# A change to a kernel

A Trainium2 kernel in raw Bass for eight cores. Each change is traced through the code before it is run; then its result is given, and at the end why.

## The inputs

From the reference program:

~~~python
D_MODEL = 2048
BATCH = 4
SEQ = 2048
DEPTH = 1
N_META = 16
D_MIX = D_MODEL
D_LRU = D_MIX // 2
D_CONF = D_MIX - D_LRU
LRU_HEADS = 16
LRU_HEAD_DIM = D_LRU // LRU_HEADS
LRU_CONV_WIDTH = 4
CONF_KERNEL = 31
LRU_C = 8.0
EPS = 1e-6
IN_COLS = 2 * D_LRU + 3 * D_CONF
def setup_inputs(seed: int = 0) -> dict:
    key = jax.random.key(seed)
    ks = jax.random.split(key, 24)
    f32 = jnp.float32
    n = lambda k, shape, s: jax.random.normal(k, shape, f32) * s
    x = n(ks[0], (BATCH, SEQ, D_MODEL), 1.0)
    meta_tokens = n(ks[1], (N_META, D_MODEL), 1.0)
    pre_norm_w = 1.0 + n(ks[2], (DEPTH, D_MODEL), 0.02)
    post_norm_w = 1.0 + n(ks[3], (DEPTH, D_MODEL), 0.02)
    w_in = n(ks[4], (DEPTH, D_MODEL, IN_COLS), D_MODEL ** -0.5)
    b_in = n(ks[5], (DEPTH, IN_COLS), 0.01)
    lru_conv_w = n(ks[6], (DEPTH, LRU_CONV_WIDTH, D_LRU), LRU_CONV_WIDTH ** -0.5)
    lru_conv_b = n(ks[7], (DEPTH, D_LRU), 0.01)
    w_gate_a = n(ks[8], (DEPTH, LRU_HEADS, LRU_HEAD_DIM, LRU_HEAD_DIM), LRU_HEAD_DIM ** -0.5)
    b_gate_a = n(ks[9], (DEPTH, D_LRU), 0.01)
    w_gate_x = n(ks[10], (DEPTH, LRU_HEADS, LRU_HEAD_DIM, LRU_HEAD_DIM), LRU_HEAD_DIM ** -0.5)
    b_gate_x = n(ks[11], (DEPTH, D_LRU), 0.01)
    a_c = jax.random.uniform(ks[12], (DEPTH, D_LRU), f32, 0.9, 0.999)
    a0 = a_c ** (1.0 / LRU_C)
    lru_lambda = jnp.log(a0) - jnp.log1p(-a0)
    conf_dw_w = n(ks[13], (DEPTH, CONF_KERNEL, D_CONF), CONF_KERNEL ** -0.5)
    conf_dw_b = n(ks[14], (DEPTH, D_CONF), 0.01)
    conf_ln_w = 1.0 + n(ks[15], (DEPTH, D_CONF), 0.02)
    conf_ln_b = n(ks[16], (DEPTH, D_CONF), 0.01)
    conf_pw_w = n(ks[17], (DEPTH, D_CONF, D_CONF), D_CONF ** -0.5)
    conf_pw_b = n(ks[18], (DEPTH, D_CONF), 0.01)
    w_out = n(ks[19], (DEPTH, D_MIX, D_MODEL), D_MIX ** -0.5)
    return {
        "x": x, "meta_tokens": meta_tokens,
        "pre_norm_w": pre_norm_w, "post_norm_w": post_norm_w,
        "w_in": w_in, "b_in": b_in,
        "lru_conv_w": lru_conv_w, "lru_conv_b": lru_conv_b,
        "w_gate_a": w_gate_a, "b_gate_a": b_gate_a,
        "w_gate_x": w_gate_x, "b_gate_x": b_gate_x,
        "lru_lambda": lru_lambda,
        "conf_dw_w": conf_dw_w, "conf_dw_b": conf_dw_b,
        "conf_ln_w": conf_ln_w, "conf_ln_b": conf_ln_b,
        "conf_pw_w": conf_pw_w, "conf_pw_b": conf_pw_b,
        "w_out": w_out,
    }
~~~

## The kernel

This version passes the check below. Parts that the changes do not touch are left out, as marked.

~~~python
import contextlib
import numpy as np
import concourse.bass as bass
import concourse.mybir as mybir
from concourse.bass_utils import run_bass_kernel_spmd
F32 = mybir.dt.float32
BF16 = mybir.dt.bfloat16
I32 = mybir.dt.int32
ALU = mybir.AluOpType
AF = mybir.ActivationFunctionType
AX = mybir.AxisListType
D = 2048
DC = 1024
# ... lines 14 to 16 left out
KT = 16
NWIN = 6
NQ = 8
PT = [(0, 348), (348, 346), (694, 346)]
OT = [(0, 512), (512, 512)]
GC_BANK = [0, 1, 2, 5]
# ... lines 23 to 42 stand in the diff
    return (1, h) if j == 2 else (j - 1, h)
def u_bank(j, h):
    if j < 2:
        return {(0, 0): 0, (1, 0): 2, (0, 1): 4, (1, 1): 0}[(j, h)]
    return 0 if h == 1 else 2
def chain_n(own, j, t):
    return 5 * j + (3 if own else 0) + t + 1
CHAIN = []
for _s in range(9):
    if _s > 0:
        CHAIN += [("cv", True, _s - 1, 0), ("cv", True, _s - 1, 1), ("r", True, _s - 1, 0), ("i", True, _s - 1, 0),
                  ("r", True, _s - 1, 1), ("i", True, _s - 1, 1)]
    if _s < 8:
        CHAIN += [("cv", False, _s, 0), ("cv", False, _s, 1), ("cv", False, _s, 2), ("r", False, _s, 0),
# ... lines 57 to 67 stand in the diff
    if n < 0:
        return {-3: (S.a_ub, u_n(7, 1)), -2: (S.v_v, u_n(7, 1)), -1: (S.a_ub, u_n(7, 0))}[n]
    j, i = n // 7, n % 7
    if i < 3:
        return S.v_xp, 3 * j + i + 1
    if i < 5:
        return S.a_g, 2 * j + i - 2
    return S.v_xo, 2 * j + i - 4
def win_q(kind, j):
    return {"ub": 2 * j, "ua": 2 * j + 1, "x": 16 + 2 * j, "g": 17 + 2 * j, "gc": 32 + j}[kind]
WIN_COL = ([c for j in range(8) for c in (24 + j, 16 + j)] + [c for j in range(8) for c in (j, 8 + j)]
           + list(range(32, 40)))
def win_free(S, q):
    if q < 16:
        return (S.t_ubh if q % 2 == 0 else S.t_uah), q // 2 + 1
    if q < 32:
        return (S.t_xo if q % 2 == 0 else S.t_g), 2 * ((q - 16) // 2) + 2
    return S.t_gc, 2 * (q - 32) + 2
def build_program():
    nc = bass.Bass("TRN2", target_bir_lowering=False)
    def din(name, shape):
        return nc.dram_tensor(name, list(shape), F32, kind="ExternalInput").ap()
# ... lines 90 to 94 left out
    pw_d = din("pw_w", (DC, DC))
# ... lines 96 to 101 left out
    out_d = nc.dram_tensor("out", [TO, D], F32, kind="ExternalOutput").ap()
    vd_d = nc.dram_tensor("vd", [DC, NQ, 132], BF16, kind="Internal").ap()
# ... lines 104 to 120 left out
    with stack:
        S = Sems()
# ... lines 123 to 128 left out
        def place(name, dims, dt, off=None):
            n = int(np.prod(dims)) * (2 if dt == BF16 else 4)
            if off is None:
                off = at[0]
                at[0] = off + (n + 31) // 32 * 32
            assert off % 4 == 0 and off + n <= SB_BYTES, (name, off, n)
            t = nc.alloc_sbuf_tensor_at(name, [128] + list(dims), dt, offset=base + off)
            return t.ap()
        vecs = place("vecs", (512,), F32)
        ident = place("ident", (128,), BF16)
        onesblk = place("onesblk", (128,), BF16)
        MU = place("mu", (128,), F32)
# ... lines 141 to 148 stand in the diff
        iota_g = place("iota_g", (128,), F32, cb0 + 1536)
        iota_h = place("iota_h", (128,), F32, cb0 + 2048)
        row1 = place("row1", (128,), F32, cb0 + 2560)
        wg0 = at[0]
        wga = place("wga", (8, 128), BF16)
# ... lines 154 to 159 left out
        HNT = place("hnt", (KT, TO), BF16)
        hntp0 = at[0]
        HNTP = place("hntp", (KT, TP), BF16)
        win0 = at[0]
        WIN = [place("win%d" % i, (KT, 128), BF16) for i in range(NWIN)]
# ... lines 165 to 177 left out
        XL = [place("xl%d" % i, (2080,), BF16) for i in range(2)]
# ... lines 179 to 196 left out
        PW = [place("pw%d" % i, (DC,), BF16, hntp0 + 16384 + i * 2048) for i in range(8)]
        ST = place("st", (8, NQ, 128), BF16, dg0)
        TT = [place("tt0", (NQ, 8, 16), BF16, dg0 + 16384), place("tt1", (NQ, 8, 16), BF16, to0 + 12288)]
        WHOME = ([wx0, cb0, dg40, dg40 + 4096, wg0]
                 + [win0 + (win_q("gc", m) % NWIN) * 4096 for m in range(2, 7)] + [cv0 + m * 4096 for m in range(6)])
        XE = [place("xe%d" % i, (D,), F32, hnt0 + i * 16384) for i in range(2)]
        OUTT = [place("outt%d" % i, (D,), F32, hnt0 + 8192 + i * 16384) for i in range(2)]
        NPOST = place("npost", (D,), F32, tp0)
        JK2 = place("jk2", (512,), BF16, to0 + 8192)
        WOUT = [place("wout%d" % i, (D,), BF16, WHOME[i]) for i in range(16)]
        PSB = [nc.alloc_psum_tensor("ps%d" % b, [128, 512], F32).ap() for b in range(8)]
        PST = [PSB[b].bitcast(BF16).rearrange("p (a b) -> p a b", a=8) for b in range(8)]
# ... lines 209 to 218 left out
        ORS = [vcol("osq", 7 * i + 6) for i in range(8)]
# ... lines 220 to 225 left out
        d_xe = [S.d_xe0, S.d_xe1]
        d_out = [S.d_out0, S.d_out1]
# ... lines 228 to 231 left out
        TB = 6
# ... lines 233 to 241 left out
        def _(e):
            def transposes(i):
# ... lines 244 to 246 left out
                else:
                    e.wait_ge(S.a_tr, i)
                    e.wait_ge(S.v_tr, i)
                n = rows(i)
                for k in range(KT):
                    ins = e.transpose(out=PST[TB + k // 8][:, k % 8, 0:n],
                                      in_=HNB[i % 3][0:n, k * 128:(k + 1) * 128], identity=ident[0:n, 0:n])
                ins.then_inc(S.t_tr, 1)
            def win_wait(q):
                e.wait_ge(d_win[q % NWIN], 16 * (q // NWIN + 1))
            def proj(q, out, rhs, k0=0, k1=KT):
                for k in range(k0, k1):
                    ins = e.matmul(out, lhsT=WIN[q % NWIN][:, k, :], rhs=rhs(k), start=(k == 0), stop=(k == KT - 1))
                return ins
            def glu_part(kind, j, i, n=1):
                e.wait_ge(S.a_tr, i + n)
                e.wait_ge(S.v_tr, i + n)
                h, o = i // 4, 128 * (i % 4)
                if i == 4 and j == 1:
                    e.wait_ge(S.a_ub if kind == "ub" else S.v_v, u_n(0, 0))
                q = win_q(kind, j)
                win_wait(q)
                ins = proj(q, PSB[u_bank(j, h) + (kind == "ua")][:, o:o + 128 * n],
                           lambda k: HNT[:, k, 128 * i:128 * (i + n)])
                if (i + n) % 4 == 0:
                    ins.then_inc(S.t_ub if kind == "ub" else S.t_ua, 1)
            def ub(j, h):
                e.wait_ge(S.a_ub, u_n(*u_before(j, h)))
                win_wait(win_q("ub", j))
                proj(win_q("ub", j), PSB[u_bank(j, h)], lambda k: HNT[:, k, 512 * h:512 * h + 512]).then_inc(S.t_ub, 1)
            def ua(j, h):
                e.wait_ge(S.v_v, u_n(*u_before(j, h)))
                win_wait(win_q("ua", j))
                proj(win_q("ua", j), PSB[u_bank(j, h) + 1], lambda k: HNT[:, k, 512 * h:512 * h + 512]).then_inc(S.t_ua, 1)
            def halo(j):
                e.wait_ge(S.a_tr, 9)
                e.wait_ge(S.v_tr, 9)
                if j > 0:
                    e.wait_ge(S.a_ubh, j)
                else:
                    e.wait_ge(S.a_ub, u_n(0, 1))
                proj(win_q("ub", j), PSB[4][:, 0:32], lambda k: HNTP[:, k, 1008:1040]).then_inc(S.t_ubh, 1)
                if j > 0:
                    e.wait_ge(S.v_vh, j)
                else:
                    e.wait_ge(S.v_v, u_n(0, 1))
                proj(win_q("ua", j), PSB[5][:, 0:32], lambda k: HNTP[:, k, 1008:1040]).then_inc(S.t_uah, 1)
            e.wait_ge(S.d_npre, 16)
            e.wait_ge(S.v_row, 1)
            for b in range(4):
                e.matmul(PSB[b], lhsT=row1[0:1, :], rhs=NROW[0:1, 512 * b:512 * b + 512], start=True,
                         stop=True).then_inc(S.t_np, 1)
            transposes(0)
            glu_part("ub", 0, 0)
            glu_part("ua", 0, 0)
            transposes(1)
            glu_part("ub", 0, 1)
            glu_part("ua", 0, 1)
            glu_part("ub", 1, 0, 2)
            transposes(2)
            glu_part("ub", 0, 2)
            glu_part("ua", 0, 2)
            transposes(3)
            glu_part("ub", 1, 2)
            glu_part("ua", 1, 0, 3)
# ... lines 312 to 317 stand in the diff
            halo(0)
# ... lines 319 to 326 stand in the diff
                ua(j, 1)
                if T_AT[j][1] is not None:
                    transposes(T_AT[j][1])
                halo(j)
            def slot_bank(n):
                sem, v = slot_free(S, n - 3)
                e.wait_ge(sem, v)
                return PSB[n % 3]
            def xp(j, t, k0=0, k1=KT):
                c0, n = PT[t]
                g = 7 * j + t
                bank = slot_bank(g) if k0 == 0 else PSB[g % 3]
                win_wait(win_q("x", j))
                ins = proj(win_q("x", j), bank[:, 0:n], lambda k: HNTP[:, k, c0:c0 + n], k0, k1)
                if k1 == KT:
                    ins.then_inc(S.t_xp, 1)
            def gate_g(j, h):
                bank = slot_bank(7 * j + 3 + h)
                win_wait(win_q("g", j))
                proj(win_q("g", j), bank, lambda k: HNT[:, k, 512 * h:512 * h + 512]).then_inc(S.t_g, 1)
            def xo(j, h, k0, k1):
                g = 7 * j + 5 + h
                bank = slot_bank(g) if k0 == 0 else PSB[g % 3]
                ins = proj(win_q("x", j), bank, lambda k: HNT[:, k, 512 * h:512 * h + 512], k0, k1)
                if k1 == KT:
                    ins.then_inc(S.t_xo, 1)
            def conv4(own, j, t):
# ... lines 354 to 357 left out
                if own:
                    e.wait_ge(S.v_xo, 2 * j + 2)
# ... lines 360 to 363 left out
                b = PSB[chain_bank("cv", own, j, t)]
                for k in range(4):
                    ins = e.matmul(b[:, 0:n], lhsT=dg4[:, j * 4 + k, :], rhs=XL[j % 2][:, o + k:o + k + n],
                                   start=(k == 0), stop=(k == 3))
                ins.then_inc(S.t_cv, 1)
            def gates(own, j, t):
                t0, n = (OT if own else PT)[t]
                xcb = XCBO if own else XCBP
                e.wait_ge(S.p_xcb, chain_n(own, j, t))
                sem, v = chain_free(S, "r", own, j, t)
                e.wait_ge(sem, v)
                e.matmul(PSB[chain_bank("r", own, j, t)][:, 0:n], lhsT=wga[:, j, :], rhs=xcb[:, t0:t0 + n],
                         start=True, stop=True).then_inc(S.t_ga, 1)
                sem, v = chain_free(S, "i", own, j, t)
                e.wait_ge(sem, v)
                e.matmul(PSB[chain_bank("i", own, j, t)][:, 0:n], lhsT=wgx[:, j, :], rhs=xcb[:, t0:t0 + n],
                         start=True, stop=True).then_inc(S.t_gx, 1)
            def conv31(g4):
                e.wait_ge(d_dg[g4 % 2], 16 * (g4 // 2 + 1))
                e.wait_ge(d_vp[g4 // 4], 128)
                if g4 == 0:
                    e.wait_ge(S.v_vh, 8)
                else:
                    e.wait_ge(S.v_c, g4)
                for i in range(4):
                    for m in range(5):
                        ins = e.matmul(PSB[5][:, 128 * i:128 * i + 128],
                                       lhsT=DG[g4 % 2][:, 40 * i + 8 * m:40 * i + 8 * m + 8, :].rearrange("p a b -> p (a b)"),
# ... lines 392 to 405 stand in the diff
            e.wait_ge(S.v_tr, 17)
            e.wait_ge(S.d_dg4, 16)
            e.wait_ge(S.v_xlz, 2)
            e.wait_ge(S.d_wga, 16)
            e.wait_ge(S.d_wgx, 16)
# ... lines 411 to 434 left out
                xo(j, 1, 8, KT)
                gates(False, j, 2)
                stats(2 * j)
                conv31(2 * j + 1)
            def turn_tokens(a):
# ... lines 440 to 446 stand in the diff
                ins.then_inc(S.t_t1, 1)
            def turn_channels(a):
                e.wait_ge(S.v_t1, a + 1)
                if a == 0:
                    e.wait_ge(S.a_r, 40)
                    e.wait_ge(S.a_i, 40)
                if a >= 2:
                    e.wait_ge(S.v_t2, a - 1)
                for q in range(NQ):
                    ins = e.transpose(out=PST[3 + a % 2][:, q, :], in_=TT[a % 2][:, q, :, :].rearrange("n g c -> n (g c)"),
                                      identity=ident)
                ins.then_inc(S.t_t2, 1)
            for m in range(16):
# ... lines 460 to 463 left out
                elif m == 3:
                    e.wait_ge(S.v_c, 16)
                else:
                    e.wait_ge(S.a_gc, m - 3)
                win_wait(win_q("gc", j))
                proj(win_q("gc", j), PSB[GC_BANK[m % 4]], lambda k: HNT[:, k, 512 * h:512 * h + 512]).then_inc(S.t_gc, 1)
# ... lines 470 to 473 left out
                elif m == 1:
                    gates(True, 7, 0)
                elif m == 2:
# ... lines 477 to 482 left out
            e.wait_ge(S.v_t2, 8)
            for m in range(16):
                hh, co = m // 8, m % 8
                if 4 <= m < 8:
                    e.wait_ge(S.a_gc, 9 + m)
                elif m >= 8:
                    e.wait_ge(S.v_pw, m - 7)
                for ci in range(8):
                    ins = e.matmul(PSB[PW_BANK[m % 8]], lhsT=PW[ci][:, co * 128:(co + 1) * 128],
                                   rhs=ST[:, ci, 4 * hh:4 * hh + 4, :].rearrange("p a b -> p (a b)"), start=(ci == 0), stop=(ci == 7))
                ins.then_inc(S.t_pw, 1)
            e.wait_ge(S.v_yl, 8)
            e.wait_ge(S.v_pw, 16)
            def outproj(i, dsl, cc):
                y = YL if cc < 8 else YC
                return e.matmul(PSB[(i % 2) * 4 + dsl], lhsT=y[:, cc % 8, i * 128:(i + 1) * 128],
                                rhs=WOUT[cc][:, dsl * 512:(dsl + 1) * 512], start=(cc == 0), stop=(cc == 15))
            for cc in range(15):
                if cc % 4 == 0:
                    e.wait_ge(d_wout[cc // 4], 64)
                for dsl in range(4):
                    outproj(0, dsl, cc)
            for dsl in range(4):
                outproj(0, dsl, 15).then_inc(S.t_op, 1)
# ... lines 507 to 513 stand in the diff
        @block.scalar
        def _(e):
            def squares(i):
                e.wait_ge(d_x[i % 4], 16 * (i // 4 + 1))
                if i > 0:
                    e.wait_ge(S.a_sq, i)
                n = rows(i)
                e.activation(out=JK[0:n, :], in_=XS[i % 4][0:n, :], func=AF.Square, accum_out=SQ[i]).then_inc(S.a_sq, 1)
            def root(i):
                e.wait_ge(S.v_sd, i + 1)
                e.activation(out=SD[i], in_=SD[i], func=AF.Sqrt).then_inc(S.a_sd, 1)
            def copy_t(i):
                e.wait_ge(S.t_tr, i + 1)
                dst, n = tr_dst(i, 0)
                e.activation(out=dst, in_=PST[TB][:, :, 0:n], func=AF.Copy).then_inc(S.a_tr, 1)
            def sigmoid_b(j, h):
                e.wait_ge(S.t_ub, u_n(j, h))
                if j >= 2:
                    e.wait_ge(S.v_v, u_n(j - 2, h))
                e.activation(out=SG[j % 2][:, 32 + 512 * h:544 + 512 * h], in_=PSB[u_bank(j, h)], func=AF.Sigmoid,
                             bias=vcol("b_in", 24 + j)).then_inc(S.a_ub, 1)
            def sigmoid_h(j):
                e.wait_ge(S.t_ubh, j + 1)
                if j >= 2:
                    e.wait_ge(S.v_vh, j - 1)
                e.activation(out=SG[j % 2][:, 0:32], in_=PSB[4][:, 0:32], func=AF.Sigmoid,
                             bias=vcol("b_in", 24 + j)).then_inc(S.a_ubh, 1)
            e.wait_ge(S.v_one, 1)
# ... lines 542 to 547 left out
                root(i)
            sigmoid_b(0, 0)
            sigmoid_b(1, 0)
            for i in range(6, 9):
                squares(i)
                copy_t(i - 1)
# ... lines 554 to 559 stand in the diff
            sigmoid_h(0)
# ... lines 561 to 567 stand in the diff
            copy_t(9)
            sigmoid_h(2)
            root(11)
            root(12)
            for j in (3, 4):
                sigmoid_b(j, 0)
                squares(13 + 2 * (j - 3))
                sigmoid_b(j, 1)
# ... lines 576 to 581 left out
            sigmoid_b(5, 0)
            sigmoid_b(5, 1)
# ... lines 584 to 586 left out
            sigmoid_b(6, 0)
            sigmoid_b(6, 1)
            copy_t(16)
            sigmoid_h(6)
            sigmoid_b(7, 0)
            sigmoid_b(7, 1)
            sigmoid_h(7)
            e.activation(out=vcol("tmp", 0, 8), in_=vcol("lam", 0, 8), func=AF.Exp, scale=-1.0).then_inc(S.a_lam, 1)
            e.wait_ge(S.a_lam, 1)
            e.activation(out=vcol("tmp", 0, 8), in_=vcol("tmp", 0, 8), func=AF.Ln, bias=vcol("one")).then_inc(S.a_lam, 1)
            def gate_r(own, j, t):
# ... lines 598 to 603 left out
                e.wait_ge(S.t_ga, chain_n(own, j, t))
                e.activation(out=(RO if own else RP)[:, t0:t0 + n], in_=PSB[chain_bank("r", own, j, t)][:, 0:n],
                             func=AF.Tanh, bias=vcol("hga", j), scale=0.5).then_inc(S.a_r, 1)
            def gate_i(own, j, t):
# ... lines 608 to 610 left out
                e.wait_ge(S.t_gx, chain_n(own, j, t))
                e.activation(out=(IO if own else IP)[:, t0:t0 + n], in_=PSB[chain_bank("i", own, j, t)][:, 0:n],
                             func=AF.Tanh, bias=vcol("hgx", j), scale=0.5).then_inc(S.a_i, 1)
            def decay(own, j):
# ... lines 615 to 617 left out
                e.wait_ge(S.a_r, last)
                e.activation(out=x, in_=r, func=AF.Exp, scale=vcol("cexp", j), bias=vcol("cexp", j)).then_inc(S.a_m2, 1)
                e.activation(out=r, in_=r, func=AF.Exp, scale=vcol("ch", j), bias=vcol("ch", j)).then_inc(S.a_a, 1)
            def mult(own, j):
                x = XO if own else XP
                e.wait_ge(S.a_m2, 2 * j + (2 if own else 1))
                e.activation(out=x, in_=x, func=AF.Sqrt, bias=vcol("qtr"), scale=-0.25).then_inc(S.a_m, 1)
            def silu_g(j, h):
                e.wait_ge(S.t_g, 2 * j + h + 1)
                e.activation(out=YL[:, j, 512 * h:512 * h + 512], in_=PSB[(7 * j + 3 + h) % 3], func=AF.Silu,
                             bias=vcol("b_in", 8 + j)).then_inc(S.a_g, 1)
            def casts(g4):
                e.wait_ge(S.v_c, g4 + 1)
# ... lines 631 to 638 stand in the diff
                if j > 0:
                    casts(2 * j - 1)
                    decay(False, j - 1)
                    gate_r(True, j - 1, 0)
                    gate_i(True, j - 1, 0)
                    gate_r(True, j - 1, 1)
# ... lines 645 to 647 left out
                if j > 0:
                    mult(False, j - 1)
                    mult(True, j - 1)
# ... lines 651 to 658 left out
            def silu_gc(m):
                j, h = m // 2, m % 2
                e.wait_ge(S.t_gc, m + 1)
                e.activation(out=YC[:, j, 512 * h:512 * h + 512], in_=PSB[GC_BANK[m % 4]], func=AF.Silu,
                             bias=vcol("b_in", 32 + j)).then_inc(S.a_gc, 1)
# ... lines 664 to 670 left out
            e.wait_ge(S.v_var, 1)
            e.activation(out=MSQ, in_=MSQ, func=AF.Ln, bias=vcol("eps")).then_inc(S.a_ln, 1)
            e.wait_ge(S.a_ln, 1)
            e.activation(out=RSTD, in_=MSQ, func=AF.Exp, scale=-0.5).then_inc(S.a_rstd, 1)
            def silu_s(a):
                e.wait_ge(S.v_cn, a + 1)
                for g in range(8 * a, 8 * a + 8):
                    e.activation(out=SP_[:, g, :], in_=C[:, g, :], func=AF.Silu, bias=vcol("lnbP", g),
                                 scale=vcol("lnwP", g)).then_inc(S.a_s, 1)
# ... lines 680 to 686 left out
            mult(False, 7)
            mult(True, 7)
            for m in range(12, 16):
                silu_gc(m)
            for i in range(8):
                for dsl in range(4):
                    e.wait_ge(S.t_op, 4 * i + dsl + 1)
                    if i == 0 and dsl == 0:
                        e.wait_ge(S.v_yl, 8)
                    else:
                        e.wait_ge(S.a_osq, 4 * i + dsl)
                    e.activation(out=JK2, in_=PSB[(i % 2) * 4 + dsl], func=AF.Square,
                                 accum_out=OSQ[i][:, dsl:dsl + 1]).then_inc(S.a_osq, 1)
                e.wait_ge(S.v_sd2, i + 1)
                e.activation(out=OSD[i], in_=OSD[i], func=AF.Sqrt).then_inc(S.a_sd2, 1)
        @block.vector
        def _(e):
            e.memset(row1, 1.0).then_inc(S.v_row, 1)
            e.memset(vcol("one"), 1.0).then_inc(S.v_one, 1)
            e.wait_ge(S.p_iota, 1)
# ... lines 707 to 709 left out
            e.wait_ge(S.p_iota, 2)
# ... lines 711 to 714 left out
            e.scalar_tensor_tensor(out=onesblk, in0=iota_g, scalar=0.5, in1=iota_h, op0=ALU.is_lt,
                                   op1=ALU.mult).then_inc(S.v_set, 1)
# ... lines 717 to 719 left out
            e.wait_ge(S.d_vecs, 16)
            e.tensor_scalar(out=vcol("hga", 0, 8), in0=vcol("bga", 0, 8), scalar1=0.5, scalar2=None,
                            op0=ALU.mult).then_inc(S.v_set, 1)
            e.tensor_scalar(out=vcol("hgx", 0, 8), in0=vcol("bgx", 0, 8), scalar1=0.5, scalar2=None,
                            op0=ALU.mult).then_inc(S.v_set, 1)
            def prep(i):
                e.wait_ge(S.a_sq, i + 1)
                e.tensor_scalar(out=SD[i], in0=SQ[i], scalar1=1.0 / D, scalar2=EPS, op0=ALU.mult,
                                op1=ALU.add).then_inc(S.v_sd, 1)
            def scale(i):
                n = rows(i)
                e.wait_ge(S.a_sd, i + 1)
                e.reciprocal(out=RS[i], in_=SD[i]).then_inc(S.v_rs, 1)
                if i >= 3:
                    e.wait_ge(S.t_tr, i - 2)
                e.wait_ge(S.v_rs, i + 1)
                e.scalar_tensor_tensor(out=HNB[i % 3][0:n, :], in0=XS[i % 4][0:n, :], scalar=RS[i], in1=NPRE[0:n, :],
                                       op0=ALU.mult, op1=ALU.mult).then_inc(S.v_hb, 1)
            def copy_t(i):
                e.wait_ge(S.t_tr, i + 1)
                dst, n = tr_dst(i, 8)
                e.tensor_copy(out=dst, in_=PST[TB + 1][:, :, 0:n]).then_inc(S.v_tr, 1)
            def glu(j, h):
                e.wait_ge(S.t_ua, u_n(j, h))
                e.wait_ge(S.a_ub, u_n(j, h))
                if j >= 3:
                    e.wait_ge(d_vd[j % 3], 16 * (j // 3))
                e.scalar_tensor_tensor(out=V[j % 3][:, 4 * h:4 * h + 4, 4:132],
                                       in0=PSB[u_bank(j, h) + 1].rearrange("p (q n) -> p q n", q=4),
                                       scalar=vcol("b_in", 16 + j),
                                       in1=SG[j % 2][:, 32 + 512 * h:544 + 512 * h].rearrange("p (q n) -> p q n", q=4),
                                       op0=ALU.add, op1=ALU.mult).then_inc(S.v_v, 1)
            def glu_h(j):
                e.wait_ge(S.t_uah, j + 1)
                e.wait_ge(S.a_ubh, j + 1)
                if j >= 3:
                    e.wait_ge(d_vd[j % 3], 16 * (j // 3))
                e.scalar_tensor_tensor(out=V[j % 3][:, :, 0:4], in0=PSB[5][:, 0:32].rearrange("p (n q) -> p q n", q=8),
                                       scalar=vcol("b_in", 16 + j),
                                       in1=SG[j % 2][:, 0:32].rearrange("p (n q) -> p q n", q=8),
                                       op0=ALU.add, op1=ALU.mult).then_inc(S.v_vh, 1)
                e.wait_ge(S.v_vh, j + 1)
                e.tensor_scalar(out=V[j % 3][:, :, 0:2], in0=V[j % 3][:, :, 0:2], scalar1=vcol("flag"), scalar2=None,
                                op0=ALU.mult).then_inc(S.v_vfix, 1)
            for b in range(4):
                e.wait_ge(S.t_np, b + 1)
                e.tensor_copy(out=NPRE[:, 512 * b:512 * b + 512], in_=PSB[b]).then_inc(S.v_np, 1)
            e.wait_ge(S.v_np, 4)
# ... lines 768 to 771 left out
                copy_t(i - 1)
                scale(i)
            glu(0, 0)
            glu(1, 0)
            for i in range(6, 9):
# ... lines 777 to 782 stand in the diff
            e.wait_ge(S.d_flag, 16)
            glu_h(0)
            glu_h(1)
            prep(9)
# ... lines 787 to 793 stand in the diff
            glu(2, 1)
            glu_h(2)
            scale(11)
            scale(12)
            for j in (3, 4):
                i = 13 + 2 * (j - 3)
                glu(j, 0)
                prep(i)
                copy_t(10 + 2 * (j - 3))
                glu(j, 1)
# ... lines 804 to 808 left out
            glu(5, 0)
            copy_t(14)
            glu(5, 1)
            copy_t(15)
            glu_h(5)
            glu(6, 0)
            copy_t(16)
            glu(6, 1)
            glu_h(6)
            e.memset(XL[0][:, 0:4], 0.0).then_inc(S.v_xlz, 1)
            e.memset(XL[1][:, 0:4], 0.0).then_inc(S.v_xlz, 1)
            glu(7, 0)
            glu(7, 1)
            glu_h(7)
            e.wait_ge(S.a_lam, 2)
            e.tensor_scalar(out=vcol("cexp", 0, 8), in0=vcol("tmp", 0, 8), scalar1=-8.0, scalar2=None,
                            op0=ALU.mult).then_inc(S.v_set, 1)
            e.tensor_scalar(out=vcol("ch", 0, 8), in0=vcol("tmp", 0, 8), scalar1=-4.0, scalar2=None,
                            op0=ALU.mult).then_inc(S.v_set, 1)
            def evac_xp(j, t):
                c0, n = PT[t]
                e.wait_ge(S.t_xp, 3 * j + t + 1)
                if j >= 2 and t == 0:
                    e.wait_ge(S.t_cv, chain_n(True, j - 2, 1))
                e.tensor_scalar(out=XL[j % 2][:, 3 + c0:3 + c0 + n], in0=PSB[(7 * j + t) % 3][:, 0:n],
                                scalar1=vcol("b_in", j), scalar2=None, op0=ALU.add).then_inc(S.v_xp, 1)
                if t == 2:
                    e.wait_ge(S.v_xp, 3 * j + t + 1)
                    e.tensor_scalar(out=XL[j % 2][:, 1024:1027], in0=XL[j % 2][:, 1024:1027], scalar1=vcol("flag"),
                                    scalar2=None, op0=ALU.mult).then_inc(S.v_xfix, 1)
            def evac_xo(j, h):
                e.wait_ge(S.t_xo, 2 * j + h + 1)
                nat = XL[j % 2][:, 3 + TP:3 + TP + TO].rearrange("p (n q) -> p n q", q=NQ)
                e.tensor_scalar(out=nat[:, :, 4 * h:4 * h + 4],
                                in0=PSB[(7 * j + 5 + h) % 3].rearrange("p (q n) -> p n q", q=4),
                                scalar1=vcol("b_in", j), scalar2=None, op0=ALU.add).then_inc(S.v_xo, 1)
            def evac_xc(own, j, t):
                t0, n = (OT if own else PT)[t]
                e.wait_ge(S.t_cv, chain_n(own, j, t))
# ... lines 848 to 851 left out
                e.tensor_scalar(out=(XO if own else XP)[:, t0:t0 + n], in0=PSB[chain_bank("cv", own, j, t)][:, 0:n],
                                scalar1=vcol("lcb", j), scalar2=None, op0=ALU.add).then_inc(S.v_xc, 1)
            def gate_in(own, j, t):
                t0, n = (OT if own else PT)[t]
                e.wait_ge(S.a_i, chain_n(own, j, t))
                e.wait_ge(S.v_xc, chain_n(own, j, t))
                i, x = (IO, XO) if own else (IP, XP)
                e.scalar_tensor_tensor(out=i[:, t0:t0 + n], in0=i[:, t0:t0 + n], scalar=1.0, in1=x[:, t0:t0 + n],
                                       op0=ALU.add, op1=ALU.mult).then_inc(S.v_i, 1)
# ... lines 861 to 865 left out
            def scan_p(j):
                e.wait_ge(S.v_u, 2 * j + 1)
                e.wait_ge(S.a_a, 2 * j + 1)
                e.tensor_tensor_scan(out=IP[:, 0:1024], data0=RP[:, 0:1024], data1=IP[:, 0:1024], initial=0.0,
                                     op0=ALU.mult, op1=ALU.add).then_inc(S.v_hin, 1)
                e.wait_ge(S.v_hin, 3 * j + 1)
                e.tensor_scalar(out=vcol("hin", j), in0=IP[:, 1023:1024], scalar1=vcol("flag"), scalar2=None,
                                op0=ALU.mult).then_inc(S.v_hin, 1)
                e.wait_ge(S.v_hin, 3 * j + 2)
                e.tensor_tensor_scan(out=IP[:, 1024:TP], data0=RP[:, 1024:TP], data1=IP[:, 1024:TP],
                                     initial=vcol("hin", j), op0=ALU.mult, op1=ALU.add).then_inc(S.v_hin, 1)
                e.wait_ge(S.v_hin, 3 * j + 3)
                e.tensor_copy(out=vcol("hst", j), in_=IP[:, TP - 1:TP]).then_inc(S.v_hst, 1)
            def scan_o(j):
                e.wait_ge(S.v_u, 2 * j + 2)
                e.wait_ge(S.a_a, 2 * j + 2)
                e.wait_ge(S.v_hst, j + 1)
                e.tensor_tensor_scan(out=IO, data0=RO, data1=IO, initial=vcol("hst", j), op0=ALU.mult,
                                     op1=ALU.add).then_inc(S.v_scan, 1)
            def y_lru(j):
                e.wait_ge(S.v_scan, j + 1)
                e.wait_ge(S.a_g, 2 * j + 2)
                y = YL[:, j, :].rearrange("p (q n) -> p q n", q=NQ)
                e.tensor_tensor(out=y, in0=IO.rearrange("p (n q) -> p q n", q=NQ), in1=y, op=ALU.mult).then_inc(S.v_yl, 1)
            def evac_c(g4):
                e.wait_ge(S.t_c31, g4 + 1)
                if g4 == 0:
                    e.wait_ge(S.d_vd0, 48)
                    e.wait_ge(S.d_vd1, 48)
                    e.wait_ge(S.d_vd2, 32)
                e.tensor_tensor(out=C[:, 4 * g4:4 * g4 + 4, :], in0=PSB[5].rearrange("p (a b) -> p a b", a=4),
                                in1=vcol("cdbP", 4 * g4, 4).unsqueeze(2).broadcast_to([128, 4, 128]),
                                op=ALU.add).then_inc(S.v_c, 1)
# ... lines 899 to 930 left out
            evac_c(15)
            evac_xc(True, 7, 0)
            evac_xc(True, 7, 1)
            e.wait_ge(S.t_sq, 16)
            e.tensor_scalar(out=MU, in0=PSB[6][:, 0:128], scalar1=1.0 / DC, scalar2=None, op0=ALU.mult).then_inc(S.v_mu, 1)
# ... lines 936 to 942 stand in the diff
                    e.wait_ge(S.a_c2, 16)
                cc = C[:, 8 * a:8 * a + 8, :]
                e.tensor_tensor(out=cc, in0=cc, in1=MU.unsqueeze(1).broadcast_to([128, 8, 128]),
                                op=ALU.subtract).then_inc(S.v_sub, 1)
            def norm(a):
                e.wait_ge(S.a_rstd, 1)
                e.wait_ge(S.v_sub, a + 1)
                cc = C[:, 8 * a:8 * a + 8, :]
                e.tensor_tensor(out=cc, in0=cc, in1=RSTD.unsqueeze(1).broadcast_to([128, 8, 128]),
                                op=ALU.mult).then_inc(S.v_cn, 1)
# ... lines 953 to 963 left out
            def evac_t1(a):
                e.wait_ge(S.t_t1, a + 1)
                if a >= 2:
                    e.wait_ge(S.t_t2, a - 1)
                e.tensor_copy(out=TT[a % 2].rearrange("n q g c -> n g q c"),
                              in_=PST[6 + a % 2].rearrange("n g (q c) -> n g q c", q=NQ)).then_inc(S.v_t1, 1)
            def evac_t2(a):
                e.wait_ge(S.t_t2, a + 1)
                e.tensor_copy(out=ST[:, a, :, :], in_=PST[3 + a % 2]).then_inc(S.v_t2, 1)
# ... lines 973 to 981 left out
            y_lru(7)
            for m in range(16):
                hh, co = m // 8, m % 8
                e.wait_ge(S.t_pw, m + 1)
                e.wait_ge(S.a_gc, 16)
# ... lines 987 to 1021 stand in the diff
                if q >= NWIN:
                    sem, v = win_free(S, q - NWIN)
                    e.wait_ge(sem, v)
                e.dma_start(out=WIN[q % NWIN], in_=win_d[WIN_COL[q]]).then_inc(d_win[q % NWIN], 16)
            def load_wout(cc):
                e.dma_start(out=WOUT[cc], in_=wout_d[cc * 128:(cc + 1) * 128, :]).then_inc(d_wout[cc // 4], 16)
            def cast_xc(own, j, t):
                t0, n = (OT if own else PT)[t]
                e.wait_ge(S.v_xc, chain_n(own, j, t))
                e.tensor_copy(out=(XCBO if own else XCBP)[:, t0:t0 + n],
                              in_=(XO if own else XP)[:, t0:t0 + n]).then_inc(S.p_xcb, 1)
            def taps(g4):
                if g4 >= 2:
                    e.wait_ge(S.t_c31, g4 - 1)
                e.dma_start(out=DG[g4 % 2], in_=taps_d[g4].rearrange("p (a b) -> p a b", b=16)).then_inc(d_dg[g4 % 2], 16)
            e.iota(iota_i, pattern=[[1, 128]], base=0, channel_multiplier=-1).then_inc(S.p_iota, 1)
            e.iota(iota_b, pattern=[[16, 8], [0, 16]], base=0, channel_multiplier=-1).then_inc(S.p_iota, 1)
            e.wait_ge(S.d_vecs, 16)
            load_win(0)
            e.wait_ge(S.d_x0, 16)
# ... lines 1042 to 1047 left out
            e.dma_start(out=wga, in_=wga_d).then_inc(S.d_wga, 16)
            e.dma_start(out=wgx, in_=wgx_d).then_inc(S.d_wgx, 16)
            e.dma_start(out=dg4, in_=dg4_d).then_inc(S.d_dg4, 16)
# ... lines 1051 to 1053 left out
            e.wait_ge(S.a_sq, 17)
# ... lines 1055 to 1074 left out
            e.wait_ge(S.t_xp, 24)
# ... lines 1076 to 1081 left out
            e.wait_ge(S.t_sq, 16)
            load_wout(1)
            e.wait_ge(S.t_cv, 40)
            load_wout(2)
            load_wout(3)
            e.wait_ge(S.t_gx, 40)
            load_wout(4)
            e.wait_ge(S.t_gc, 6)
            load_wout(5)
            for m in range(4):
                e.wait_ge(S.t_gc, 2 * (3 + m) + 2)
                load_wout(6 + m)
                if m < 3:
# ... lines 1095 to 1107 stand in the diff
                if i >= 4:
                    e.wait_ge(S.a_sq, i - 3)
                    e.wait_ge(S.v_hb, i - 3)
                if 2 <= i < 8:
                    e.wait_ge(d_x[(i - 2) % 4], 16 * ((i - 2) // 4 + 1))
                e.dma_start(out=XS[i % 4][0:rows(i), :], in_=x_src(i)).then_inc(d_x[i % 4], 16)
            def ship_v(j):
                e.wait_ge(S.v_v, u_n(j, 1))
                e.wait_ge(S.v_vfix, j + 1)
                e.dma_start(out=vd_d[128 * j:128 * j + 128], in_=V[j % 3]).then_inc(d_vd[j % 3], 16)
            def fetch_v(pair):
                for j in (2 * pair, 2 * pair + 1):
                    e.wait_ge(d_vd[j % 3], 16 * (j // 3 + 1))
                for q in range(NQ):
                    e.dma_start(out=VP[16 * q:16 * q + 16, 16 * pair:16 * pair + 16, :],
                                in_=vd_q[q, :, 16 * pair:16 * pair + 16, :]).then_inc(d_vp[pair], 16)
            e.dma_start(out=vecs[:, 0:NVEC], in_=vec_d[:, 0:NVEC]).then_inc(S.d_vecs, 16)
            e.dma_start(out=NROW[0:1, :], in_=npre_d).then_inc(S.d_npre, 16)
            load_x(0)
            load_x(1)
            e.dma_start(out=vcol("flag"), in_=flag_d).then_inc(S.d_flag, 16)
            for i in range(2, 13):
                load_x(i)
            ship_v(0)
# ... lines 1132 to 1141 stand in the diff
            ship_v(5)
            fetch_v(2)
            ship_v(6)
            ship_v(7)
            fetch_v(3)
            e.wait_ge(S.d_wout3, 64)
            e.wait_ge(S.v_hst, 8)
            e.dma_start(out=NPOST, in_=npost_d).then_inc(S.d_npost, 16)
            e.wait_ge(S.t_gc, 16)
            for i in range(2):
                e.dma_start(out=XE[i], in_=xo_q[i]).then_inc(d_xe[i], 16)
# ... lines 1153 to 1162 stand in the diff
            e.wait_ge(S.d_out0, 256)
            e.wait_ge(S.d_out1, 256)
    return nc
_CACHE = {}
def _layout(inp):
    f = np.float32
# ... lines 1169 to 1217 left out
    for core in range(8):
# ... lines 1219 to 1238 left out
    for core in range(8):
# ... lines 1240 to 1242 left out
~~~

## The check

Each version is built for the chip and then run in the instruction-level simulator with its race detector on. The run must end, and the outputs must be finite and agree with the reference within bounds. A version can fail by a data race, a semaphore race, a deadlock, NaN or inf, wrong values, a read of memory that it has not written, or a refusal by the build. The simulator fills memory that was never written with NaN and refuses most reads of bytes that still belong to an earlier tile.

## Change 1, to the kernel above

~~~diff
--- before.py
+++ after.py
@@ -23,20 +23,20 @@
 PW_BANK = [3, 4, 6, 7, 0, 1, 2, 5]
 NT = 17
 SEMS = (
-    "t_t1 t_t2 v_t1 v_t2 v_one d_vd2 v_xo d_dg4 d_wout0 d_wout1 d_wout2 d_wout3 d_dg0 d_dg1 t_np v_np v_row d_x0 d_x1 d_x2 d_x3 d_vecs d_flag d_npre d_wga d_wgx "
+    "v_on t_t1 t_t2 v_t1 v_t2 v_one d_vd2 v_xo d_dg4 d_wout0 d_wout1 d_wout2 d_wout3 d_dg0 d_dg1 t_np v_np v_row d_x0 d_x1 d_x2 d_x3 d_vecs d_flag d_npre d_wga d_wgx "
     "d_win0 d_win1 d_win2 d_win3 d_win4 d_win5 d_pw d_npost d_xe0 d_xe1 d_out0 d_out1 "
     "d_vd0 d_vd1 d_vp0 d_vp1 d_vp2 d_vp3 "
-    "p_iota p_xcb p_res "
+    "p_iota p_xcb "
     "v_set v_sd v_rs v_hb v_tr v_v v_vh v_vfix v_xp v_xfix v_xc v_i v_u v_hin v_hst v_scan v_yl v_c "
-    "v_mu v_msq v_var v_sub v_cn v_pw v_tot v_sd2 v_rs2 v_ot v_res v_xlz "
-    "a_lam a_sq a_sd a_tr a_ub a_ubh a_r a_i a_m2 a_a a_m a_g a_gc a_cb a_c2 a_ln a_rstd a_s "
+    "v_mu v_msq v_var v_sub v_cn v_pw v_tot v_sd2 v_rs2 v_res v_xlz "
+    "a_lam a_sq a_sd a_tr a_ub a_ubh a_r a_i a_m2 a_a a_m a_g a_gc a_c2 a_ln a_rstd a_s "
     "a_osq a_sd2 "
-    "t_tr t_ub t_ua t_ubh t_uah t_xp t_xo t_g t_gc t_cv t_ga t_gx t_c31 t_mean t_sq t_pw t_op"
+    "t_tr t_ub t_ua t_ubh t_uah t_xp t_xo t_g t_gc t_cv t_ga t_gx t_c31 t_sq t_pw t_op"
 ).split()
 class Sems:
     pass
 def u_n(j, h):
-    return {(0, 0): 1, (1, 0): 2, (0, 1): 3, (1, 1): 4}[(j, h)] if j < 2 else 2 * j + h + 1
+    return {(0, 0): 1, (1, 0): 2, (2, 0): 3, (0, 1): 4, (1, 1): 5}.get((j, h), 2 * j + h + 1)
 def u_before(j, h):
     if j < 2:
         return (0, 0) if (j, h) == (1, 1) else None
@@ -57,11 +57,11 @@
                   ("i", False, _s, 0), ("r", False, _s, 1), ("i", False, _s, 1), ("r", False, _s, 2),
                   ("i", False, _s, 2)]
 def chain_bank(kind, own, j, t):
-    return 3 + CHAIN.index((kind, own, j, t)) % 2
+    return (3, 4, 7)[CHAIN.index((kind, own, j, t)) % 3]
 def chain_free(S, kind, own, j, t):
-    m = CHAIN.index((kind, own, j, t)) - 2
+    m = CHAIN.index((kind, own, j, t)) - 3
     if m < 0:
-        return (S.v_v, u_n(7, 0)) if m == -2 else (S.a_ubh, 8)
+        return {-3: (S.v_v, u_n(7, 0)), -2: (S.a_ubh, 8), -1: (S.v_tr, 17)}[m]
     k2, o2, j2, t2 = CHAIN[m]
     return {"cv": S.v_xc, "r": S.a_r, "i": S.a_i}[k2], chain_n(o2, j2, t2)
 def slot_free(S, n):
@@ -141,8 +141,7 @@
         MSQ = place("msq", (128,), F32)
         RSTD = place("rstd", (128,), F32)
         cb0 = at[0]
-        CB = [place("cb%d" % i, (512,), BF16) for i in range(2)]
-        C2B = [place("c2b%d" % i, (512,), BF16) for i in range(2)]
+        CCB = [place("ccb%d" % i, (2, 512), BF16) for i in range(2)]
         iota_i = place("iota_i", (128,), I32, cb0)
         iota_b = place("iota_b", (128,), I32, cb0 + 512)
         iota_f = place("iota_f", (128,), F32, cb0 + 1024)
@@ -312,6 +311,10 @@
             for i in range(3, 8):
                 glu_part("ub", 0, i)
                 glu_part("ua", 0, i)
+                if i == 5:
+                    ub(2, 0)
+                elif i == 6:
+                    ua(2, 0)
                 transposes(i + 1)
                 glu_part("ub", 1, i)
                 glu_part("ua", 1, i)
@@ -319,8 +322,9 @@
             halo(1)
             T_AT = {2: (9, None), 3: (10, 11), 4: (12, 13), 5: (14, 15), 6: (16, None), 7: (None, None)}
             for j in range(2, 8):
-                ub(j, 0)
-                ua(j, 0)
+                if j > 2:
+                    ub(j, 0)
+                    ua(j, 0)
                 ub(j, 1)
                 if T_AT[j][0] is not None:
                     transposes(T_AT[j][0])
@@ -392,14 +396,10 @@
                                        rhs=VP[:, 4 * g4 + i, 4 - m:132 - m], start=(m == 0), stop=(m == 4))
                 ins.then_inc(S.t_c31, 1)
             def stats(g4):
-                e.wait_ge(S.a_cb, g4 + 1)
-                for i in range(4):
-                    ins = e.matmul(PSB[6][:, 0:128], lhsT=onesblk, rhs=CB[g4 % 2][:, 128 * i:128 * i + 128],
-                                   start=(g4 == 0 and i == 0), stop=(g4 == 15 and i == 3))
-                ins.then_inc(S.t_mean, 1)
                 e.wait_ge(S.a_c2, g4 + 1)
                 for i in range(4):
-                    ins = e.matmul(PSB[7][:, 0:128], lhsT=onesblk, rhs=C2B[g4 % 2][:, 128 * i:128 * i + 128],
+                    ins = e.matmul(PSB[6][:, 0:256].rearrange("p (a b) -> p a b", a=2), lhsT=onesblk,
+                                   rhs=CCB[g4 % 2][:, :, 128 * i:128 * i + 128],
                                    start=(g4 == 0 and i == 0), stop=(g4 == 15 and i == 3))
                 ins.then_inc(S.t_sq, 1)
             e.wait_ge(S.a_tr, 17)
@@ -440,7 +440,10 @@
                 e.wait_ge(S.a_s, 8 * a + 8)
                 if a == 0:
                     e.wait_ge(S.v_var, 1)
-                if a >= 2:
+                elif a == 1:
+                    e.wait_ge(S.a_r, 40)
+                    e.wait_ge(S.a_i, 40)
+                else:
                     e.wait_ge(S.v_t1, a - 1)
                 for g in range(8):
                     ins = e.transpose(out=PST[6 + a % 2][:, g, :], in_=SP_[:, 8 * a + g, :], identity=ident)
@@ -507,7 +510,7 @@
             for i in range(1, 8):
                 for dsl in range(4):
                     if i >= 2:
-                        e.wait_ge(S.v_ot, 4 * (i - 2) + dsl + 1)
+                        e.wait_ge(S.v_on, 4 * (i - 2) + dsl + 1)
                     for cc in range(15):
                         outproj(i, dsl, cc)
                     outproj(i, dsl, 15).then_inc(S.t_op, 1)
@@ -554,6 +557,7 @@
                 root(i)
             squares(9)
             squares(10)
+            sigmoid_b(2, 0)
             sigmoid_b(0, 1)
             sigmoid_b(1, 1)
             copy_t(8)
@@ -561,7 +565,6 @@
             sigmoid_h(1)
             root(9)
             root(10)
-            sigmoid_b(2, 0)
             squares(11)
             squares(12)
             sigmoid_b(2, 1)
@@ -631,8 +634,9 @@
                 if g4 >= 2:
                     e.wait_ge(S.t_sq, g4 - 1)
                 src = C[:, 4 * g4:4 * g4 + 4, :]
-                e.activation(out=CB[g4 % 2].rearrange("p (a b) -> p a b", a=4), in_=src, func=AF.Copy).then_inc(S.a_cb, 1)
-                e.activation(out=C2B[g4 % 2].rearrange("p (a b) -> p a b", a=4), in_=src, func=AF.Square).then_inc(S.a_c2, 1)
+                e.activation(out=CCB[g4 % 2][:, 0, :].rearrange("p (a b) -> p a b", a=4), in_=src, func=AF.Copy)
+                e.activation(out=CCB[g4 % 2][:, 1, :].rearrange("p (a b) -> p a b", a=4), in_=src,
+                             func=AF.Square).then_inc(S.a_c2, 1)
             e.wait_ge(S.v_set, 12)
             e.wait_ge(S.v_hb, 17)
             for j in range(8):
@@ -777,6 +781,7 @@
                 prep(i)
                 copy_t(i - 1)
                 scale(i)
+            glu(2, 0)
             glu(0, 1)
             glu(1, 1)
             copy_t(8)
@@ -787,7 +792,6 @@
             prep(10)
             scale(9)
             scale(10)
-            glu(2, 0)
             prep(11)
             prep(12)
             copy_t(9)
@@ -936,7 +940,7 @@
             e.wait_ge(S.v_mu, 1)
             e.tensor_tensor(out=MSQ, in0=MU, in1=MU, op=ALU.mult).then_inc(S.v_msq, 1)
             e.wait_ge(S.v_msq, 1)
-            e.scalar_tensor_tensor(out=MSQ, in0=PSB[7][:, 0:128], scalar=1.0 / DC, in1=MSQ, op0=ALU.mult,
+            e.scalar_tensor_tensor(out=MSQ, in0=PSB[6][:, 128:256], scalar=1.0 / DC, in1=MSQ, op0=ALU.mult,
                                    op1=ALU.subtract).then_inc(S.v_var, 1)
             def centre(a):
                 if a == 0:
@@ -987,35 +991,35 @@
                 y = YC[:, co, 512 * hh:512 * hh + 512]
                 e.scalar_tensor_tensor(out=y, in0=PSB[PW_BANK[m % 8]], scalar=vcol("pwb", co), in1=y, op0=ALU.add,
                                        op1=ALU.mult).then_inc(S.v_pw, 1)
-            def out_slice(i, dsl):
+            def weigh(i, dsl):
                 sl = slice(512 * dsl, 512 * dsl + 512)
-                e.scalar_tensor_tensor(out=OUTT[i % 2][:, sl], in0=PSB[(i % 2) * 4 + dsl], scalar=ORS[i],
-                                       in1=NPOST[:, sl], op0=ALU.mult, op1=ALU.mult).then_inc(S.v_ot, 1)
-            def add_slice(i, dsl):
+                e.wait_ge(S.a_osq, 4 * i + dsl + 1)
+                if i == 0 and dsl == 0:
+                    e.wait_ge(S.d_npost, 16)
+                if i >= 2 and dsl == 0:
+                    e.wait_ge(d_out[i % 2], 64 * (i // 2))
+                e.tensor_tensor(out=OUTT[i % 2][:, sl], in0=PSB[(i % 2) * 4 + dsl], in1=NPOST[:, sl],
+                                op=ALU.mult).then_inc(S.v_on, 1)
+            def finish(i, dsl):
                 sl = slice(512 * dsl, 512 * dsl + 512)
-                e.wait_ge(S.v_ot, 4 * i + dsl + 1)
-                e.wait_ge(d_xe[i % 2], 16 * (i // 2 + 1))
-                e.tensor_tensor(out=OUTT[i % 2][:, sl], in0=OUTT[i % 2][:, sl], in1=XE[i % 2][:, sl],
-                                op=ALU.add).then_inc(S.v_res, 1)
+                e.wait_ge(S.v_on, 4 * i + dsl + 1)
+                e.scalar_tensor_tensor(out=OUTT[i % 2][:, sl], in0=OUTT[i % 2][:, sl], scalar=ORS[i],
+                                       in1=XE[i % 2][:, sl], op0=ALU.mult, op1=ALU.add).then_inc(S.v_res, 1)
             for i in range(8):
+                for dsl in range(3):
+                    weigh(i, dsl)
                 e.wait_ge(S.a_osq, 4 * i + 4)
                 e.tensor_reduce(out=OTOT[i], in_=OSQ[i], axis=AX.X, op=ALU.add).then_inc(S.v_tot, 1)
                 e.wait_ge(S.v_tot, i + 1)
                 e.tensor_scalar(out=OSD[i], in0=OTOT[i], scalar1=1.0 / D, scalar2=EPS, op0=ALU.mult,
                                 op1=ALU.add).then_inc(S.v_sd2, 1)
+                weigh(i, 3)
                 e.wait_ge(S.a_sd2, i + 1)
                 e.reciprocal(out=ORS[i], in_=OSD[i]).then_inc(S.v_rs2, 1)
                 e.wait_ge(S.v_rs2, i + 1)
-                if i == 0:
-                    e.wait_ge(S.d_npost, 16)
-                if i >= 2:
-                    e.wait_ge(d_out[i % 2], 64 * (i // 2))
-                out_slice(i, 0)
-                out_slice(i, 1)
-                add_slice(i, 1)
-                out_slice(i, 2)
-                out_slice(i, 3)
-                add_slice(i, 3)
+                e.wait_ge(d_xe[i % 2], 16 * (i // 2 + 1))
+                for dsl in range(4):
+                    finish(i, dsl)
         @block.gpsimd
         def _(e):
             def load_win(q):
@@ -1095,13 +1099,6 @@
                     e.wait_ge(S.t_t1, 2 * m + 2)
                     load_wout(10 + 2 * m)
                     load_wout(11 + 2 * m)
-            for i in range(8):
-                for dsl in (0, 2):
-                    sl = slice(512 * dsl, 512 * dsl + 512)
-                    e.wait_ge(S.v_ot, 4 * i + dsl + 1)
-                    e.wait_ge(d_xe[i % 2], 16 * (i // 2 + 1))
-                    e.tensor_tensor(out=OUTT[i % 2][:, sl], in0=OUTT[i % 2][:, sl], in1=XE[i % 2][:, sl],
-                                    op=ALU.add).then_inc(S.p_res, 1)
         @block.sync
         def _(e):
             def load_x(i):
@@ -1132,10 +1129,10 @@
             ship_v(1)
             load_x(13)
             load_x(14)
-            fetch_v(0)
             load_x(15)
             ship_v(2)
             load_x(16)
+            fetch_v(0)
             ship_v(3)
             fetch_v(1)
             ship_v(4)
@@ -1153,10 +1150,7 @@
             for i in range(8):
                 for dsl in range(4):
                     sl = slice(512 * dsl, 512 * dsl + 512)
-                    if dsl % 2 == 0:
-                        e.wait_ge(S.p_res, 2 * i + dsl // 2 + 1)
-                    else:
-                        e.wait_ge(S.v_res, 2 * i + dsl // 2 + 1)
+                    e.wait_ge(S.v_res, 4 * i + dsl + 1)
                     e.dma_start(out=out_q[i, :, sl], in_=OUTT[i % 2][:, sl]).then_inc(d_out[i % 2], 16)
                 if i < 6:
                     e.dma_start(out=XE[i % 2], in_=xo_q[i + 2]).then_inc(d_xe[i % 2], 16)
~~~

### Trace

**Step 1, the hunks in order.**
- `SEMS`: adds `v_on`; drops `p_res`, `v_ot`, `a_cb`, `t_mean`.
- `u_n`: unit (2,0) becomes number 3, with (0,1)=4 and (1,1)=5.
- `chain_bank`/`chain_free`: three banks (3, 4, 7), free distance 3.
- `CCB`: two (2,512) bf16 tiles replace `CB` and `C2B`.
- PE loop: `ub(2,0)` at i=5, `ua(2,0)` at i=6, skipped later for j=2.
- `stats`: one N=256 group into bank 6.
- `turn_tokens`: a==1 waits on `a_r`, `a_i`.
- `outproj` loop: waits on `v_on`.
- Scalar and vector: the (2,0) sigmoid and glu move earlier; `casts` loses one increment; variance reads bank 6.
- Output: `weigh`/`finish` replace `out_slice`/`add_slice`; the gpsimd adds go; sync waits on `v_res` and moves `fetch_v(0)`.

**Step 2, unit numbering.** Does every engine count in the new order?
- PE: i=3 raises `t_ub` to 1 and 2. `ub(2,0)` at i=5 makes 3. At i=7 the (0,1) part makes 4 and the (1,1) part makes 5. `t_ua` follows the same order.
- Scalar: `a_ub` goes (0,0), (1,0), (2,0), (0,1), (1,1).
- Vector: glu(0,0), (1,0), (2,0), (0,1), (1,1).
- (2,1) evaluates to 2*2+1+1=6 and (3,0) to 7, so the formula joins on without a gap.

**Step 3, banks and buffers of the early unit.** `u_bank(2,0)` is 2, so banks 2 and 3, last used by (1,0). `ub` waits `a_ub` >= `u_n(1,0)`=2 and `ua` waits `v_v` >= 2, the two readers of those banks. The open (0,1) and (1,1) work sits in banks 4, 5 and 0, 1. HNT columns 0..511 need tiles 0 to 3, which earlier `glu_part` waits cover. `sigmoid_b(2,0)` overwrites the first half of SG[0] after `v_v` >= `u_n(0,0)`=1. `glu(2,0)` fills V[2] for the first time. Weights are q=4 and 5, guarded by `win_wait`; the lines loading them are left out.

**Step 4, does the move close a cycle?** PE reaches `ua(2,0)` at i=6 needing `v_v`=2, which vector has raised before its i=6..8 loop. Scalar has `copy_t(5..7)` before `sigmoid_b(2,0)`, so `transposes(8)` (needing `a_tr` 8) is not held by it. Vector's `glu(2,0)` needs `t_ua` 3 and `a_ub` 3; both precede `copy_t(8)`, which only `transposes(9)` and `halo` need. `squares(10)` needs `load_x(10)`, hence `a_sq` 7 and `v_hb` 7, met inside the loops. Later, `halo(0)` waits 4 and `sigmoid_b(2,1)` waits `v_v` >= 4, both reached. No cycle in the printed order.

**Step 5, chain of three banks.** n=0 uses bank 3 and waits `v_v` 15 (glu(7,0) reads bank 3). n=1 uses bank 4 and waits `a_ubh` 8. n=2 uses bank 7 and waits `v_tr` 17, the reader of PST[7]. For n=9 (cv, own, 0, 0), bank 3, the wait is on entry 6, (i, past, 0, 1): `a_i` >= 2, its reader. The last, n=119, is bank 4 (119%3=2 corrects this: bank 7) and waits on entry 116, (r, own, 7, 0): `a_r` >= 39. Distance 3 is the same bank every time.

Could the looser distance lose an order that SBUF buffers relied on? `cast_xc` overwrites XCBP after `v_xc`, hence after `t_cv` of a convolution queued behind the old gates. The Trainium skill's TensorE page says matmuls complete in program order, so those reads are over. The extra waits in `evac_xc` and `gate_r` are left out and undecided.

**Step 6, bank 7 handed on.** Its squares sum is gone. `turn_tokens(1)` writes PST[7] after `a_r` 40 and `a_i` 40; the last cv reads are implied, since gates wait `p_xcb` 40, after `v_xc` 40. Could those waits stall? The matching matmuls are `gates(True, 7, ...)`, with `gates(True, 7, 0)` printed at m==1, and `turn_channels(0)` already needs the same values. The exact place of the calls is left out.

**Step 7, stats.** CCB takes 2*2048=4096 bytes, equal to the former 4*1024, so `cb0`+3072 overlays and WOUT[1] still fit. The output [128,2,128] fp32 is 1 KiB in bank 6, and the rhs is [128,2,128]; shapes agree. One start at g4=0,i=0 clears the bank's bits, later matmuls add, so columns 0:128 hold the sum and 128:256 the squares. MU waits `t_sq` 16; variance follows on vector. `turn_tokens(0)` waits `v_var` before reusing bank 6.

**Step 8, Copy without an increment.** `stats` reads half 0 of CCB, written by the Copy, but waits only on the Square's `a_c2`. Is the Copy finished? ScalarE's queue is strict FIFO per the Trainium skill's PSUM page, but it does not state write-completion order for back-to-back ACTIVATEs. The earlier code's `centre` overwrites C after `a_c2` 16 alone, though Copy also reads C; this supports reads, not strictly writes. The Copy precedes a same-length Square in one in-order pipeline, so a failure is unlikely, yet this remains the weakest edge. Reuse of CCB waits `t_sq` >= g4-1, the full reader.

**Step 9, output.** `v_on` runs 4i+dsl+1, since dsl 0..2 precede 3. For i=2 PE waits `v_on` 1..4 on banks 0..3; each `weigh` follows `a_osq` 4i+dsl+1, so both the Square's read and vector's read are done, and the two never share the bank at once. `weigh` has one PSUM input, which is legal. OUTT reuse at i=2 waits `d_out0` 64, at i=6 192, against four stores of 16 per row block. `finish` waits `v_on`, `v_rs2` and `d_xe`. NPOST is covered by `d_npost`. The value is (p*npost)*rstd+x, the old result reassociated.

Does scalar's Sqrt wait deadlock? `v_sd2` precedes `weigh(i,3)` and needs `a_osq` 4i+4 only. Sync stores after `v_res` 4i+dsl+1, and reloads XE after 4i+4. Final counts: 4*4*16=256.

**Step 10, `fetch_v(0)` later.** It still precedes `ship_v(3)`, so `d_vd0` >= 16 and `d_vd1` >= 16 are met only by ships 0 and 1. `load_x(16)` waits `a_sq` 13 and `v_hb` 13, neither needing VP.

**Step 11, weighing.** No certain fault appears. The riskiest new access is PE's read of CCB half 0, closed by the Square's `then_inc(S.a_c2, 1)` through ScalarE's order; should it not count, a data race would be the first failure. Next come the left-out call positions. The forecast is a pass.

Verdict before the run: it passes the check (chance of passing: 80 in 100).

### Result

The version passed the check. It also gave the right result on a Trainium2 chip.

## Why change 1 passed

A near version failed with a data race:

~~~text
PsumBankConflict: PSUM bank conflict (core 0): DVE READ(ps0) and the earlier Activation READ(ps0) both use PSUM bank 0, partitions 0-31, and nothing orders them: the earlier instruction is Activation instruction #337 and engine DVE is only synchronized with Activation instructions through #336.
Prior Instruction I-5462 : ACT Activation out=[dt.bfloat16@jk2_116_set:[[512, 128], [1, 512]], dt.float32@vecs_43_set+386:[[512, 128], [1, 1]]] in=[dt.float32@ps0_set:[[512, 128], [1, 512]], 0, 1, 0] func=ActivationFunctionType.Square  update:S[s_a_osq]++1
[cut]
~~~

From that version to this one:

~~~diff
--- before.py
+++ after.py
@@ -512,5 +512,4 @@
                     if i >= 2:
                         e.wait_ge(S.v_on, 4 * (i - 2) + dsl + 1)
-                        e.wait_ge(S.a_osq, 4 * (i - 2) + dsl + 1)
                     for cc in range(15):
                         outproj(i, dsl, cc)
@@ -995,5 +994,5 @@
             def weigh(i, dsl):
                 sl = slice(512 * dsl, 512 * dsl + 512)
-                e.wait_ge(S.t_op, 4 * i + dsl + 1)
+                e.wait_ge(S.a_osq, 4 * i + dsl + 1)
                 if i == 0 and dsl == 0:
                     e.wait_ge(S.d_npost, 16)
@@ -1008,5 +1007,5 @@
                                        in1=XE[i % 2][:, sl], op0=ALU.mult, op1=ALU.add).then_inc(S.v_res, 1)
             for i in range(8):
-                for dsl in range(4):
+                for dsl in range(3):
                     weigh(i, dsl)
                 e.wait_ge(S.a_osq, 4 * i + 4)
@@ -1015,4 +1014,5 @@
                 e.tensor_scalar(out=OSD[i], in0=OTOT[i], scalar1=1.0 / D, scalar2=EPS, op0=ALU.mult,
                                 op1=ALU.add).then_inc(S.v_sd2, 1)
+                weigh(i, 3)
                 e.wait_ge(S.a_sd2, i + 1)
                 e.reciprocal(out=ORS[i], in_=OSD[i]).then_inc(S.v_rs2, 1)
~~~

The easiest place to break is the output tail, where `weigh` now reads `PSB[(i % 2) * 4 + dsl]` early. ScalarE's `AF.Square` into `JK2` reads the same bank, so two engines read one PSUM bank. The deciding rule is on the Trainium skill's PSUM page: two engines on one bank and quadrant collide, reads against reads included. The message applies that rule.

Here `e.wait_ge(S.a_osq, 4 * i + dsl + 1)` holds VectorE until that bank's Square has incremented `a_osq`. The next Square reads another bank.

The near version waited on `e.wait_ge(S.t_op, 4 * i + dsl + 1)`. That is satisfied when the matmul group ends, which also releases the Square. Nothing ordered the two reads, and the message names this: DVE READ(ps0) against Activation READ(ps0), with DVE synchronised only through #336 and the Square #337. The value of `i` is not named; bank 0 means `dsl` 0 and an even `i`.

The same line makes PE's `a_osq` wait superfluous: `v_on` comes after `weigh`, which comes after `a_osq`, so one wait on `v_on` frees the bank from both readers. Before change 1, `e.wait_ge(S.a_osq, 4 * i + 4)` preceded every `out_slice`, which protected those reads.

The trace in hindsight. Step 9 decided it: "each `weigh` follows `a_osq` 4i+dsl+1", so "the two never share the bank at once". That is the order whose absence failed the near version.

One phrase in step 9 is false: `v_sd2` "needs `a_osq` 4i+4 only". It also waits `v_tot` i+1 and, being on vector's queue, sits behind `weigh(i, 0)`, which waits `d_out` 64*(i//2) from i=2 on. No cycle follows, since those stores need only row block i-2.

Step 8's phrase "after `a_c2` 16 alone" is false as well: before change 1 VectorE waited `t_sq` 16 ahead of `centre`, and `stats(15)` raised that count only after waiting `a_cb` 16, so the Copy's own increment was ordered too and the earlier code lends no support to leaving it out. Step 8 left open the Copy without an increment; the checker accepted it, and the chip run gave the right result without proving the order. Steps 3, 5 and 6 leaned partly on left-out lines.

To carry over. When a VectorE read of a PSUM bank is moved ahead of, or beside, a ScalarE read of that bank, check that waits order one of the two reads after the other (here VectorE's wait on `a_osq`) and not just both after the matmul, because two reads on one bank and quadrant also collide.
